# A change to a kernel

A Trainium2 kernel in Tile. Each change is traced through the code before it is run; then its result is given, and at the end why.

## The inputs

From the reference program:

~~~python
D_MODEL = 1024
BATCH = 1
SEQ = 512
DEPTH = 2
CHUNK = 64
EPS = 1e-6
HEAD_DIM = 64
H_A = D_MODEL // (2 * HEAD_DIM)
A_PREV_CHUNKS = 8
MAX_REL_DIST = 256
H_B = D_MODEL // (2 * HEAD_DIM)
H_B_KV = H_B // 4
B_WINDOW = 128
B_PREV_CHUNKS = B_WINDOW // CHUNK
ATTN_PROJ = 3 * H_A * HEAD_DIM + H_B * HEAD_DIM + 2 * H_B_KV * HEAD_DIM
D_INNER = 2 * D_MODEL
SSM_HEAD_DIM = 64
SSM_HEADS = D_INNER // SSM_HEAD_DIM
SSM_GROUPS = 4
SSM_STATE = 128
SSM_CONV = 4
SSD_CHUNK = 64
SSM_CONV_CH = D_INNER + 2 * SSM_GROUPS * SSM_STATE
SSM_PROJ = D_INNER + SSM_CONV_CH + SSM_HEADS
D_FF = ((8 * D_MODEL // 3 + 127) // 128) * 128
FFN_CONV = 3
kernel_name = "chunk_causal_hybrid_attn_ssd_convffn"
_drawn_inputs = setup_inputs
def setup_inputs(seed: int = 0) -> dict:
    key = jax.random.key(seed)
    ks = jax.random.split(key, 24)
    n_even, n_odd = (DEPTH + 1) // 2, DEPTH // 2
    nrm = lambda k, shape, scale: jax.random.normal(k, shape, jnp.float32) * scale
    dt0 = jnp.exp(jax.random.uniform(ks[15], (n_odd, SSM_HEADS), jnp.float32,
                                     np.log(1e-3), np.log(1e-1)))
    return {
        "x": nrm(ks[0], (BATCH, SEQ, D_MODEL), 1.0),
        "norm_mix": 1.0 + nrm(ks[1], (DEPTH, D_MODEL), 0.05),
        "norm_ffn": 1.0 + nrm(ks[2], (DEPTH, D_MODEL), 0.05),
        "attn_w_in": nrm(ks[3], (n_even, D_MODEL, ATTN_PROJ), D_MODEL ** -0.5),
        "attn_w_out": nrm(ks[4], (n_even, (H_A + H_B) * HEAD_DIM, D_MODEL), ((H_A + H_B) * HEAD_DIM) ** -0.5),
        "relpos_table": nrm(ks[5], (n_even, H_A, 2 * MAX_REL_DIST + 1), 0.2),
        "q_norm_a": 1.0 + nrm(ks[6], (n_even, HEAD_DIM), 0.05),
        "k_norm_a": 1.0 + nrm(ks[7], (n_even, HEAD_DIM), 0.05),
        "q_norm_b": 1.0 + nrm(ks[8], (n_even, HEAD_DIM), 0.05),
        "k_norm_b": 1.0 + nrm(ks[9], (n_even, HEAD_DIM), 0.05),
        "sinks": nrm(ks[10], (n_even, H_B), 0.5),
        "ssm_w_in": nrm(ks[11], (n_odd, D_MODEL, SSM_PROJ), D_MODEL ** -0.5),
        "ssm_conv_w": nrm(ks[12], (n_odd, SSM_CONV, SSM_CONV_CH), SSM_CONV ** -0.5),
        "ssm_conv_b": nrm(ks[13], (n_odd, SSM_CONV_CH), 0.02),
        "ssm_dt_bias": dt0 + jnp.log(-jnp.expm1(-dt0)),
        "ssm_a_log": jnp.log(jax.random.uniform(ks[14], (n_odd, SSM_HEADS), jnp.float32, 1.0, 16.0)),
        "ssm_d": 1.0 + nrm(ks[16], (n_odd, SSM_HEADS), 0.1),
        "ssm_norm": 1.0 + nrm(ks[17], (n_odd, D_INNER), 0.05),
        "ssm_w_out": nrm(ks[18], (n_odd, D_INNER, D_MODEL), D_INNER ** -0.5),
        "ffn_w_in": nrm(ks[19], (DEPTH, D_MODEL, 2 * D_FF), D_MODEL ** -0.5),
        "ffn_conv_w": nrm(ks[20], (DEPTH, FFN_CONV, D_FF), FFN_CONV ** -0.5),
        "ffn_conv_b": nrm(ks[21], (DEPTH, D_FF), 0.02),
        "ffn_w_out": nrm(ks[22], (DEPTH, D_FF, D_MODEL), D_FF ** -0.5),
    }
def setup_inputs(seed=0):
    import zlib
    import numpy as np
    out = dict(_drawn_inputs(seed))
    spreads = {}
    factors = {'q_norm_a': 8.0,
     'k_norm_a': 8.0,
     'q_norm_b': 5.695,
     'k_norm_b': 4.854,
     'sinks': 3.01,
     'ssm_conv_b': 2.855,
     'ffn_conv_b': 3.706,
     'relpos_table': 3.413}
    for name, (base, spread) in spreads.items():
        noise = np.random.default_rng([zlib.crc32(name.encode()), seed]).standard_normal(out[name].shape)
        drawn = base * np.exp(spread * noise) if base else spread * noise
        out[name] = __import__('jax').numpy.asarray(drawn.astype(out[name].dtype))
    for name, factor in factors.items():
        out[name] = (out[name] * factor).astype(out[name].dtype)
    return out
~~~

## The kernel

This version passes the check below.

~~~python
from contextlib import ExitStack
from itertools import islice
import concourse.bass as bass
import concourse.tile as tile
from concourse import mybir
from concourse._compat import with_exitstack
F32 = mybir.dt.float32
F32R = mybir.dt.float32r
I32 = mybir.dt.int32
AF = mybir.ActivationFunctionType
ALU = mybir.AluOpType
AX = mybir.AxisListType
P = 128
S = 512
NT = S // P
KD = 8
NF = 22
FPARTS = ((0, 8), (8, 16), (16, 22))
EPS = 1e-6
NEG = -1e30
C_NM = (0, 8)
C_NF = (16, 24)
C_FW = (32, 32 + 88)
C_SW = 208
C_SNW = 328
C_SD = 344
C_QK = 360
C_DTB = 364
C_ALOG = 365
C_SINK = 366
NPAR = 374
BUFS = {"s": 46, "d": 6, "c": 14}
@with_exitstack
def trunk(ctx: ExitStack, tc: tile.TileContext, xin, w_ai, w_ao_b, w_ao_a, relp, w_si, w_so,
          w_fi, w_fo_a, w_fo_b, par, cst, out):
    nc = tc.nc
    con = ctx.enter_context(tc.tile_pool(name="con", bufs=1))
    sp = ctx.enter_context(tc.tile_pool(name="sp", bufs=1))
    wp = ctx.enter_context(tc.tile_pool(name="wp", bufs=4))
    sm = ctx.enter_context(tc.tile_pool(name="sm", bufs=12))
    dp = ctx.enter_context(tc.tile_pool(name="dp", bufs=1, space=bass.MemoryType.DRAM))
    ps = ctx.enter_context(tc.tile_pool(name="ps", bufs=3, space=bass.MemoryType.PSUM))
    ps2 = ctx.enter_context(tc.tile_pool(name="ps2", bufs=2, space=bass.MemoryType.PSUM))
    uid = [0]
    def nm(s):
        uid[0] += 1
        return f"{s}{uid[0]}"
    def slot(dt=F32, tag="s"):
        return sp.tile([P, S], dt, tag=tag, bufs=BUFS[tag], name=nm(tag))
    def dslot():
        return slot(tag="d")
    def cslot():
        return slot(tag="c")
    def mmps():
        return ps.tile([P, S], F32, tag="mm", name=nm("mm"))
    def axps():
        return ps.tile([P, S], F32, tag="ax", name=nm("ax"))
    def pops():
        return ps2.tile([P, S], F32, tag="po", name=nm("po"))
    def small(n):
        return sm.tile([P, 16], F32, tag="sm", name=nm("sm"))[:, :n]
    X = [con.tile([P, S], F32, tag=f"x{k}", name=f"x{k}") for k in range(KD)]
    pt = con.tile([P, NPAR], F32, name="pt")
    nc.scalar.dma_start(pt, par)
    ident = con.tile([P, P], F32, name="ident")
    tri = con.tile([P, P], F32, name="tri")
    nc.scalar.dma_start(ident, cst[:, 0:P])
    nc.scalar.dma_start(tri, cst[:, P:2 * P])
    ones = con.tile([P, P], F32, name="ones")
    nc.gpsimd.memset(ones, 1.0)
    nc.vector.tensor_scalar(pt[:, C_FW[0]:C_SNW], pt[:, C_FW[0]:C_SNW], 0.5, None, ALU.mult)
    nc.vector.tensor_scalar(pt[:, C_QK:C_QK + 1], pt[:, C_QK:C_QK + 1], 0.125, None, ALU.mult)
    nc.vector.tensor_scalar(pt[:, C_QK + 2:C_QK + 3], pt[:, C_QK + 2:C_QK + 3], 0.125, None, ALU.mult)
    def col(c):
        return pt[:, c:c + 1]
    def wload(src, n=1024):
        raw = wp.tile([P, 1024], F32, tag="wr", name=nm("wr"))
        h = wp.tile([P, 1024], F32R, tag="wh", name=nm("wh"))
        lo = wp.tile([P, 1024], F32R, tag="wl", name=nm("wl"))
        nc.sync.dma_start(raw[:, :n], src)
        nc.scalar.copy(h[:, :n], raw[:, :n])
        nc.vector.tensor_tensor(lo[:, :n], raw[:, :n], h[:, :n].bitcast(F32), ALU.subtract)
        return h, lo
    def mm3(dst, quads, start=True, stop=True):
        seq = [(q[0], q[2]) for q in quads] + [(q[1], q[2]) for q in quads] + [(q[0], q[3]) for q in quads]
        n = len(seq)
        for i, (a, b) in enumerate(seq):
            nc.tensor.matmul(dst, a, b, start=start and i == 0, stop=stop and i == n - 1)
    def split_scaled(src, g):
        h = slot(F32R)
        lo = slot(F32R)
        nc.scalar.activation(h, src, AF.Copy, scale=g)
        nc.vector.scalar_tensor_tensor(lo, src, g, h.bitcast(F32), ALU.mult, ALU.subtract)
        return h, lo
    def rsqrt(v, n):
        y, t = small(n), small(n)
        yi = y.bitcast(I32)
        nc.vector.tensor_scalar(yi, v.bitcast(I32), 1, None, ALU.logical_shift_right)
        nc.vector.tensor_scalar(yi, yi, -1, 0x5F3759DF, ALU.mult, ALU.add)
        for i in range(3):
            nc.vector.tensor_tensor(t, y, y, ALU.mult)
            nc.vector.scalar_tensor_tensor(t, t, -0.5, v, ALU.mult, ALU.mult)
            nc.vector.scalar_tensor_tensor(y, t, 1.5, y, ALU.add, ALU.mult)
        return y
    class Sq:
        def __init__(self, n, pool):
            self.acc, self.i, self.n, self.pool = None, 0, n, pool
        def add(self, src):
            sq = dslot()
            if self.pool == "squares":
                nc.gpsimd.tensor_tensor(sq, src, src, ALU.mult)
            else:
                nc.scalar.activation(sq, src, AF.Square)
            self.i += 1
            if self.acc is None:
                self.acc = sq
            else:
                eng = nc.gpsimd if self.pool == "adds" and self.i < self.n else nc.vector
                dst = dslot()
                eng.tensor_tensor(dst, self.acc, sq, ALU.add)
                self.acc = dst
        def rstd(self, n):
            tp = axps()
            for t in range(NT):
                nc.tensor.transpose(tp[:, t * P:(t + 1) * P], self.acc[:, t * P:(t + 1) * P], ident)
            ss = small(NT)
            nc.vector.tensor_reduce(ss, tp.rearrange("p (t c) -> p t c", t=NT), AX.X, ALU.add)
            v = small(NT)
            nc.vector.tensor_scalar(v, ss, 1.0 / n, EPS, ALU.mult, ALU.add)
            return rsqrt(v, NT)
        def rows(self, r):
            d = dslot()
            nc.vector.tensor_tensor(
                d.rearrange("p (t c) -> p t c", t=NT), ident.unsqueeze(1).to_broadcast([P, NT, P]),
                r.unsqueeze(2).to_broadcast([P, NT, P]), ALU.mult)
            bp = axps()
            for t in range(NT):
                nc.tensor.matmul(bp[:, t * P:(t + 1) * P], ones, d[:, t * P:(t + 1) * P], start=True, stop=True)
            R = slot()
            nc.scalar.copy(R, bp)
            return R
    class Operand:
        def __init__(self, g0, pool="adds"):
            self.g0, self.h, self.l, self.sq = g0, [None] * KD, [None] * KD, Sq(KD, pool)
        def take(self, k):
            self.h[k], self.l[k] = split_scaled(X[k], col(self.g0 + k))
            self.sq.add(X[k])
    def accumulate(m, acc, nxt=None):
        nc.vector.tensor_tensor(X[m], X[m], acc, ALU.add)
        if nxt is not None:
            nxt.take(m)
    def store(m):
        nc.sync.dma_start(out[m], X[m])
    def weave(a, ta, b, tb):
        pa = pb = 0.0
        da = db = False
        while not (da and db):
            if not da and (db or pa / ta <= pb / tb):
                c = next(a, None)
                da = c is None
                pa += c or 0.0
            else:
                c = next(b, None)
                db = c is None
                pb += c or 0.0
    def chain(*gens):
        for g in gens:
            yield from g
    def attention(op, nxt, w0):
        r = con.tile([P, NT], F32, name="ra")
        nc.vector.tensor_copy(r, op.sq.rstd(1024))
        r2 = con.tile([P, NT], F32, name="ra2")
        nc.vector.scalar_tensor_tensor(r2, r, 1.0 / 64, r, ALU.mult, ALU.mult)
        nsink = con.tile([P, 8], F32, name="nsink")
        nc.vector.tensor_scalar(nsink, pt[:, C_SINK:C_SINK + 8], -1.0, None, ALU.mult)
        dist = con.tile([P, 256], F32, name="dist")
        nc.sync.dma_start(dist, cst[:, 2 * P:2 * P + 256])
        def proj(grp):
            w = w0 if grp == 0 else [wload(w_ai[grp, i]) for i in range(2)]
            for t in range(NT):
                u = mmps()[:, :256]
                ts = slice(t * P, (t + 1) * P)
                hs = [(op.h[k][:, ts], op.l[k][:, ts], w[k // 4][0][:, (k % 4) * 256:(k % 4 + 1) * 256],
                       w[k // 4][1][:, (k % 4) * 256:(k % 4 + 1) * 256]) for k in range(KD)]
                seq = [(a, c) for a, b, c, d in hs] + [(a, d) for a, b, c, d in hs] + [(b, c) for a, b, c, d in hs]
                for i, (a, b) in enumerate(seq):
                    nc.tensor.matmul(u, a, b, start=i == 0, stop=i == len(seq) - 1)
                yield t, u
        def raw_heads(u, nh, t, ss):
            c = dslot()[:, :nh * 64]
            nc.scalar.copy(c, u)
            sq = dslot()[:, :nh * 64]
            nc.scalar.activation(sq, c, AF.Square)
            nc.vector.tensor_reduce(ss[:, t * nh:(t + 1) * nh], sq.rearrange("p (h d) -> p h d", h=nh), AX.X, ALU.add)
            return c
        def head_scales(ss, nh):
            n = NT * nh
            v = small(n)
            ex = lambda a: a.unsqueeze(2).to_broadcast([P, NT, nh])
            w3 = lambda a: a.rearrange("p (t h) -> p t h", t=NT)
            nc.vector.tensor_tensor(w3(v), w3(ss), ex(r2), ALU.mult)
            nc.vector.tensor_scalar(v, v, EPS, None, ALU.add)
            f = rsqrt(v, n)
            nc.vector.tensor_tensor(w3(f), w3(f), ex(r), ALU.mult)
            return f
        def turn(qn, b):
            tp = axps()
            for t in range(NT):
                nc.tensor.transpose(tp[:, t * P:(t + 1) * P], qn[t][:, b * P:(b + 1) * P], ident)
            return tp
        HALF = (slice(0, 64), slice(64, P))
        def split_half(dst, src, g, i, lo, lo_rows):
            own = HALF[i]
            nc.scalar.activation(dst[own, :], src[own, :], AF.Copy, scale=g[own, :])
            nc.vector.scalar_tensor_tensor(lo[lo_rows, :], src[own, :], g[own, :], dst[own, :].bitcast(F32),
                                           ALU.mult, ALU.subtract)
        def queries(qn, g):
            res = []
            for b in range(2):
                tp = turn(qn, b)
                for i in range(2):
                    q = slot(F32R)
                    split_half(q, tp, g, i, q, HALF[1 - i])
                    res.append(q)
            return res
        def keys(kn, g):
            hi, lo = [], []
            for b in range(2):
                tp = turn(kn, b)
                kl = slot(F32R)
                for i in range(2):
                    kh = slot(F32R)
                    split_half(kh, tp, g, i, kl, HALF[i])
                    nc.scalar.activation(kh[HALF[1 - i], :], tp[HALF[i], :], AF.Copy, scale=g[HALF[i], :])
                    hi.append(kh)
                lo.append(kl)
            return hi, lo
        def keys_shared(kn, g):
            hi, lo = [], []
            for b in range(2):
                tp = turn(kn, b)
                h, rem = slot(F32R), slot(F32R)
                nc.scalar.activation(h, tp, AF.Copy, scale=g)
                nc.vector.scalar_tensor_tensor(rem, tp, g, h.bitcast(F32), ALU.mult, ALU.subtract)
                hi.append(h)
                lo.append(rem)
            return hi, lo
        def kv_b(res):
            raw, vs, kn = [], [], []
            ss = small(2 * NT)
            for t, u in proj(0):
                raw.append(raw_heads(u[:, :P], 2, t, ss))
                if t == 0:
                    vt = slot()
                v = vt[:, t * P:(t + 1) * P]
                nc.scalar.activation(v, u[:, P:256], AF.Copy, scale=r[:, t:t + 1])
                vs.append(v)
            f = head_scales(ss, 2)
            for t in range(NT):
                q = dslot()[:, :256]
                nc.vector.tensor_tensor(
                    q.rearrange("p (h e d) -> p h e d", h=2, e=2),
                    raw[t].rearrange("p (h d) -> p h d", h=2).unsqueeze(2).to_broadcast([P, 2, 2, 64]),
                    f[:, 2 * t:2 * t + 2].unsqueeze(2).unsqueeze(3).to_broadcast([P, 2, 2, 64]), ALU.mult)
                kn.append(q)
            res["vb"] = vs
            def late():
                res["kb"] = keys_shared(kn, col(C_QK + 3))
            return late
        def scores(i, q, kh, kl, p, k0, width, bias, init, sink):
            own = HALF[i]
            full = max(width, 256)
            sc = axps()
            ts, ks = slice(p * P, (p + 1) * P), slice(k0, k0 + full)
            nc.tensor.matmul(sc[:, :full], q[:, ts], kh[:, ks], start=True, stop=False)
            nc.tensor.matmul(sc[:, :full], q[own, ts], kl[own, ks], start=False, stop=True)
            sc = sc[:, :width]
            e = cslot()[:, :width]
            st = small(4)
            nc.vector.tensor_tensor_reduce(e, sc, bias, -1.0, init, ALU.add, ALU.min, st[:, 0:1])
            nc.scalar.activation(e, e, AF.Exp, bias=st[:, 0:1], scale=-1.0, accum_out=st[:, 1:2])
            if sink is not None:
                nc.scalar.activation(st[:, 2:3], sink, AF.Exp, bias=st[:, 0:1], scale=1.0)
                nc.vector.tensor_tensor(st[:, 1:2], st[:, 1:2], st[:, 2:3], ALU.add)
            nc.vector.reciprocal(st[:, 3:4], st[:, 1:2])
            nc.vector.tensor_scalar(e, e, st[:, 3:4], None, ALU.mult)
            return e
        def flip(e, width):
            tp = axps()[:, :width]
            for b in range(width // P):
                nc.tensor.transpose(tp[:, b * P:(b + 1) * P], e[:, b * P:(b + 1) * P], ident)
            pT = cslot()[:, :width]
            nc.scalar.copy(pT, tp)
            return pT
        def finish_pair(po):
            h = slot(F32R)
            lo = slot(F32R)
            nc.scalar.copy(h, po)
            nc.vector.tensor_tensor(lo, po, h.bitcast(F32), ALU.subtract)
            return h, lo
        def pv(po, units, p, kts, vap):
            n = len(kts)
            for j, kt in enumerate(kts):
                for i in range(2):
                    nc.tensor.matmul(po[i * 64:(i + 1) * 64, p * P:(p + 1) * P], vap(i, kt),
                                     units[i][:, j * P:(j + 1) * P], start=j == 0, stop=j == n - 1)
        def heads(outs, score_fn, span, vap):
            units = [(j, p) for j in range(2) for p in range(NT)]
            n = len(units)
            es, fl, po = {}, {}, None
            for x in range(n + 2):
                if x < n:
                    es[x] = [score_fn(units[x][0], i, units[x][1]) for i in range(2)]
                    yield 1.0
                if 1 <= x <= n:
                    fl[x - 1] = [flip(e, span(units[x - 1][1])[1] * P) for e in es.pop(x - 1)]
                    yield 1.0
                if x >= 2:
                    j, p = units[x - 2]
                    if p == 0:
                        po = pops()
                    k0, w = span(p)
                    pv(po, fl.pop(x - 2), p, range(k0, k0 + w), lambda i, kt: vap(j, i, kt))
                    if p == NT - 1:
                        outs.append(finish_pair(po))
                    yield 1.0
        def heads_b(outs, q, k, vs, half):
            bias = {}
            def score(j, i, p):
                h = half * 4 + j * 2 + i
                if p == 0:
                    bias[i] = cslot()[:, :256]
                    nc.gpsimd.tensor_scalar(bias[i], dist, -(2.0 ** -(h + 1)), None, ALU.mult)
                k0, n = span(p)
                return scores(i, q[2 * j + i], k[0][half], k[1][half], p, k0 * P, n * P, bias[i][:, 256 - n * P:],
                              nsink[:, h:h + 1], col(C_SINK + h))
            def span(p):
                return max(0, p - 1), min(2, p + 1)
            return heads(outs, score, span, lambda j, i, kt: vs[kt][:, half * 64:(half + 1) * 64])
        def heads_a(outs, q, k, vs, half):
            bias = {}
            def score(j, i, p):
                h = half * 4 + j * 2 + i
                if p == 0:
                    bias[i] = cslot()
                    nc.sync.dma_start(bias[i], relp[h])
                    nc.gpsimd.memset(bias[i][0:64, 448:512], NEG)
                n = (p + 1) * P
                return scores(i, q[2 * j + i], k[0][2 * j + i], k[1][j], p, 0, n, bias[i][:, S - n:], 1e30, None)
            return heads(outs, score, lambda p: (0, p + 1),
                         lambda j, i, kt: vs[kt][:, (j * 2 + i) * 64:(j * 2 + i + 1) * 64])
        def out_part(w_src, nk, per, o, last):
            for c in range(KD // per):
                wh, wl = wload(w_src[c])
                for mi in range(per):
                    m = c * per + mi
                    acc = mmps()
                    quads = []
                    for k in range(nk):
                        s0 = k * per * P + mi * P
                        quads.append((wh[:, s0:s0 + P], wl[:, s0:s0 + P], o[k][0], o[k][1]))
                    mm3(acc, quads)
                    accumulate(m, acc, nxt if last else None)
                    yield 0.65 * nk
        def qk_parts(res, grps, late=None):
            for name, grp, gcol in grps:
                raw, vs = [], []
                ss = small(4 * NT) if gcol is not None else None
                for t, u in proj(grp):
                    if gcol is None:
                        if t % 2 == 0:
                            vt = slot()
                        v = vt[:, t % 2 * 256:(t % 2 + 1) * 256]
                        nc.scalar.activation(v, u, AF.Copy, scale=r[:, t:t + 1])
                        vs.append(v)
                    else:
                        raw.append(raw_heads(u, 4, t, ss))
                    if t == 2 and late is not None:
                        late()
                        late = None
                    yield 2.6
                if gcol is None:
                    res[name] = vs
                    continue
                f = head_scales(ss, 4)
                for t in range(NT):
                    w = raw[t].rearrange("p (h d) -> p h d", h=4)
                    nc.vector.tensor_tensor(w, w, f[:, 4 * t:4 * t + 4].unsqueeze(2).to_broadcast([P, 4, 64]), ALU.mult)
                def late(name=name, raw=raw, gcol=gcol):
                    res[name] = (queries if name[0] == "q" else keys)(raw, gcol)
            if late is not None:
                late()
        def run(gen):
            for _ in gen:
                pass
        gq, gk = col(C_QK), col(C_QK + 1)
        gqb = col(C_QK + 2)
        d = {}
        oB, oA0, oA1 = [], [], []
        run(qk_parts(d, [("q0", 1, gqb)], kv_b(d)))
        weave(heads_b(oB, d["q0"], d["kb"], d["vb"], 0), 24, qk_parts(d, [("q1", 2, gqb), ("qa0", 3, gq)]), 8 * 2.6)
        weave(heads_b(oB, d["q1"], d["kb"], d["vb"], 1), 24,
              qk_parts(d, [("ka0", 4, gk), ("va0", 5, None)]), 8 * 2.6)
        weave(heads_a(oA0, d["qa0"], d["ka0"], d["va0"], 0), 24,
              qk_parts(d, [("qa1", 6, gq), ("ka1", 7, gk), ("va1", 8, None)]), 12 * 2.6)
        weave(heads_a(oA1, d["qa1"], d["ka1"], d["va1"], 1), 24,
              chain(out_part(w_ao_b, 4, 2, oB, False), out_part(w_ao_a[0], 2, 4, oA0, False)), 24 * 1.3 * 0.9)
        run(out_part(w_ao_a[1], 2, 4, oA1, True))
    def ffn(layer, op, nxt):
        R = op.sq.rows(op.sq.rstd(1024))
        cw = C_FW[layer]
        G = [None] * NF
        def dense(src):
            wh, wl = wload(src)
            acc = mmps()
            mm3(acc, [(wh[:, k * P:(k + 1) * P], wl[:, k * P:(k + 1) * P], op.h[k], op.l[k]) for k in range(KD)])
            return acc
        def in_tile(f):
            g = dslot()
            nc.vector.tensor_tensor(g, dense(w_fi[layer, f, 0]), R, ALU.mult)
            c = dslot()
            nc.scalar.activation(c, g, AF.Identity, bias=col(cw + 4 * f + 3), scale=col(cw + 4 * f + 2))
            for j, sh in ((1, 1), (0, 2)):
                nc.vector.scalar_tensor_tensor(c[:, sh:], g[:, :S - sh], col(cw + 4 * f + j), c[:, sh:],
                                               ALU.mult, ALU.add)
            th = dslot()
            nc.scalar.activation(th, c, AF.Tanh)
            nc.vector.scalar_tensor_tensor(c, th, 1.0, c, ALU.add, ALU.mult)
            u = dslot()
            nc.vector.tensor_tensor(u, dense(w_fi[layer, f, 1]), R, ALU.mult)
            nc.vector.tensor_tensor(u, u, c, ALU.mult)
            h = slot(F32R)
            lo = slot(F32R)
            nc.scalar.copy(h, u)
            nc.vector.tensor_tensor(lo, u, h.bitcast(F32), ALU.subtract)
            G[f] = (h, lo)
        def out_tile(p, m):
            f0, f1 = FPARTS[p]
            n = (f1 - f0) * P
            wh, wl = wload(w_fo_a[layer, p, m] if p < 2 else w_fo_b[layer, m], n)
            acc = mmps()
            mm3(acc, [(wh[:, i * P:(i + 1) * P], wl[:, i * P:(i + 1) * P], *G[f0 + i]) for i in range(f1 - f0)])
            if p < 2:
                accumulate(m, acc)
            else:
                accumulate(m, acc, nxt)
                if nxt is None:
                    store(m)
        for f in range(0, 9):
            in_tile(f)
        for m in range(KD):
            out_tile(0, m)
        for f in range(9, 17):
            in_tile(f)
        for m in range(4):
            out_tile(1, m)
        for f in range(17, 22):
            in_tile(f)
        for m in range(4, KD):
            out_tile(1, m)
        for m in range(KD):
            out_tile(2, m)
    def ssd(op, nxt):
        R = op.sq.rows(op.sq.rstd(1024))
        xh, xl = [], []
        def normalise(k0, k1):
            for k in range(k0, k1):
                xn = dslot()
                nc.vector.scalar_tensor_tensor(xn, X[k], col(op.g0 + k), R, ALU.mult, ALU.mult)
                h = slot(F32R)
                lo = slot(F32R)
                nc.scalar.copy(h, xn)
                nc.vector.tensor_tensor(lo, xn, h.bitcast(F32), ALU.subtract)
                xh.append(h)
                xl.append(lo)
        def dense(i, h, lo):
            wh, wl = wload(w_si[i])
            acc = mmps()
            mm3(acc, [(wh[:, k * P:(k + 1) * P], wl[:, k * P:(k + 1) * P], h[k], lo[k]) for k in range(KD)])
            return acc
        def cst128(name):
            return con.tile([P, P], F32, name=name)
        def conv(i, ti, early=False):
            if early:
                g = dslot()
                nc.vector.tensor_tensor(g, dense(i, op.h, op.l), R, ALU.mult)
            else:
                g = dense(i, xh, xl)
            w0 = C_SW + 5 * ti
            c = slot()
            nc.scalar.activation(c, g, AF.Identity, bias=col(w0 + 4), scale=col(w0 + 3))
            for sh in (1, 2, 3):
                nc.vector.scalar_tensor_tensor(c[:, sh:], g[:, :S - sh], col(w0 + 3 - sh), c[:, sh:],
                                               ALU.mult, ALU.add)
            th = dslot()
            nc.scalar.activation(th, c, AF.Tanh)
            nc.vector.scalar_tensor_tensor(c, th, 1.0, c, ALU.add, ALU.mult)
            return c
        a_neg = con.tile([P, 1], F32, name="a_neg")
        nc.scalar.activation(a_neg, col(C_ALOG), AF.Exp)
        nc.vector.tensor_scalar(a_neg, a_neg, -1.0, None, ALU.mult)
        raw = dense(0, op.h, op.l)
        v = con.tile([P, P], F32, name="v")
        for c in range(NT):
            cs = slice(32 * c, 32 * c + 32)
            nc.vector.tensor_tensor(v[cs, :], raw[cs, c * P:(c + 1) * P], R[cs, c * P:(c + 1) * P], ALU.mult)
        dtok, acs, elast, ew = cst128("dtok"), cst128("acs"), cst128("elast"), cst128("ew")
        scr = dp.tile([P, P], F32, name="scr")
        ta = con.tile([P, S], F32, name="ta")
        e, s2, q, da = (ta[:, i * P:(i + 1) * P] for i in range(4))
        def softplus():
            nc.vector.tensor_scalar(v, v, col(C_DTB), None, ALU.add)
            nc.scalar.activation(e, v, AF.Abs)
            nc.scalar.activation(e, e, AF.Exp, scale=-1.0)
            nc.vector.tensor_scalar(q, e, 2.0, None, ALU.add)
            nc.vector.reciprocal(q, q)
            nc.vector.tensor_tensor(e, e, q, ALU.mult)
            nc.vector.tensor_tensor(s2, e, e, ALU.mult)
            nc.vector.tensor_scalar(q, s2, 1.0 / 13, None, ALU.mult)
            for b in (11, 9, 7, 5, 3):
                nc.vector.scalar_tensor_tensor(q, q, 1.0 / b, s2, ALU.add, ALU.mult)
            nc.vector.scalar_tensor_tensor(q, q, 1.0, e, ALU.add, ALU.mult)
            nc.vector.tensor_scalar(v, v, 0.0, None, ALU.max)
            nc.vector.scalar_tensor_tensor(v, q, 2.0, v, ALU.mult, ALU.add)
            nc.vector.tensor_scalar(da, v, a_neg, None, ALU.mult)
        def dt_turn():
            tp = axps()
            nc.tensor.transpose(tp[:, 0:P], v, ident)
            nc.tensor.transpose(tp[:, P:2 * P], da, ident)
            nc.scalar.copy(dtok, tp[:, 0:P])
            nc.scalar.copy(s2, tp[:, P:2 * P])
        def dt_sums():
            cp = axps()
            nc.tensor.matmul(cp[:, 0:P], tri, s2, start=True, stop=True)
            nc.tensor.matmul(cp[:, P:2 * P], s2, tri, start=True, stop=True)
            nc.tensor.matmul(cp[:, 2 * P:3 * P], ones, s2, start=True, stop=True)
            nc.scalar.copy(q, cp[:, P:2 * P])
            nc.sync.dma_start(scr, q)
            nc.scalar.copy(acs, cp[:, 0:P])
            nc.scalar.activation(elast, cp[:, 2 * P:3 * P], AF.Exp)
            nc.vector.tensor_tensor(ew, cp[:, 2 * P:3 * P], acs, ALU.subtract)
            nc.scalar.activation(ew, ew, AF.Exp)
        def gate(i):
            u = dense(i, xh, xl)
            z = slot()
            nc.scalar.activation(z, u, AF.Tanh, scale=0.5)
            nc.vector.scalar_tensor_tensor(z, z, 1.0, u, ALU.add, ALU.mult)
            return z
        v8 = lambda a, n: a.rearrange("p (h c) -> p h c", h=n)
        def scan_fns(g, bT, cT, xs):
            def ahead(c):
                cs = slice(c * P, (c + 1) * P)
                hc = c * 32 + g * 8
                bc = []
                for hf in range(2):
                    b = cslot()
                    src = scr[hc + 4 * hf:hc + 4 * hf + 4, :]
                    nc.sync.dma_start(b, bass.AP(tensor=src.tensor, offset=src.offset, ap=[[0, P], [1, S]]))
                    bc.append(b)
                m = axps()
                nc.tensor.matmul(m[:, 0:P], bT[:, cs], cT[:, cs], start=True, stop=True)
                nc.tensor.transpose(m[:, P:2 * P], bT[:, cs], ident)
                cb = cslot()
                nc.vector.tensor_tensor(cb[:, 0:P], m[:, 0:P], tri, ALU.mult)
                nc.scalar.copy(cb[:, P:2 * P], m[:, P:2 * P])
                xt = axps()
                for j in range(4):
                    nc.tensor.transpose(xt[:, j * P:(j + 1) * P], xs[j][:, cs], ident)
                xdt = cslot()
                nc.vector.tensor_tensor(v8(xdt, 8), v8(xt, 8),
                                        dtok[:, hc:hc + 8].unsqueeze(2).to_broadcast([P, 8, 64]), ALU.mult)
                mt, ce = [], []
                for hf in range(2):
                    hs = hc + 4 * hf
                    t = cslot()
                    for i in range(4):
                        nc.scalar.activation(t[:, i * P:(i + 1) * P], bc[hf][:, i * P:(i + 1) * P], AF.Relu,
                                             bias=acs[:, hs + i:hs + i + 1], scale=-1.0)
                    nc.scalar.activation(t, t, AF.Exp, scale=-1.0)
                    nc.vector.tensor_tensor(v8(t, 4), v8(t, 4),
                                            cb[:, 0:P].unsqueeze(1).to_broadcast([P, 4, P]), ALU.mult)
                    mt.append(t)
                    if c > 0:
                        nc.scalar.activation(bc[hf], bc[hf], AF.Exp)
                        nc.vector.tensor_tensor(v8(bc[hf], 4), v8(bc[hf], 4),
                                                cT[:, cs].unsqueeze(1).to_broadcast([P, 4, P]), ALU.mult)
                        ce.append(bc[hf])
                return cb, xdt, mt, ce
            def step(c, state, cb, xdt, mt, ce):
                cs = slice(c * P, (c + 1) * P)
                hc = c * 32 + g * 8
                new = None
                if c < NT - 1:
                    xw = cslot()
                    nc.vector.tensor_tensor(v8(xw, 8), v8(xdt, 8),
                                            ew[:, hc:hc + 8].unsqueeze(2).to_broadcast([P, 8, 64]), ALU.mult)
                    sps = axps()
                    nc.tensor.matmul(sps, cb[:, P:2 * P], xw, start=True, stop=True)
                    new = cslot()
                    if state is None:
                        nc.scalar.copy(new, sps)
                    else:
                        nc.vector.tensor_tensor(v8(new, 8), v8(state, 8),
                                                elast[:, hc:hc + 8].unsqueeze(2).to_broadcast([P, 8, 64]), ALU.mult)
                        nc.vector.tensor_tensor(new, new, sps, ALU.add)
                yp = pops()
                for j in range(4):
                    for i in range(2):
                        h = 2 * j + i
                        nc.tensor.matmul(yp[i * 64:(i + 1) * 64, j * P:(j + 1) * P], xdt[:, h * 64:(h + 1) * 64],
                                         mt[h // 4][:, (h % 4) * P:(h % 4 + 1) * P], start=True, stop=c == 0)
                    if c > 0:
                        for i in range(2):
                            h = 2 * j + i
                            nc.tensor.matmul(yp[i * 64:(i + 1) * 64, j * P:(j + 1) * P],
                                             state[:, h * 64:(h + 1) * 64],
                                             ce[h // 4][:, (h % 4) * P:(h % 4 + 1) * P], start=False, stop=True)
                for j in range(4):
                    nc.vector.scalar_tensor_tensor(xs[j][:, cs], xs[j][:, cs], col(C_SD + 4 * g + j),
                                                   yp[:, j * P:(j + 1) * P], ALU.mult, ALU.add)
                return new
            return ahead, step
        def scan(ahead, step, prev):
            state = None
            for c in range(1, NT + 1):
                cur = None
                if c < NT:
                    cur = ahead(c)
                    yield 1.0
                state = step(c - 1, state, *prev)
                yield 1.0
                prev = cur
        def gated(g, ys, zs, res):
            sq = Sq(4, None)
            for j in range(4):
                nc.vector.scalar_tensor_tensor(ys[j], ys[j], 0.5, zs[j], ALU.mult, ALU.mult)
                sq.add(ys[j])
            yield 1.0
            r = sq.rstd(512)
            yield 1.0
            Rg = sq.rows(r)
            yield 1.0
            for j in range(4):
                nc.vector.scalar_tensor_tensor(ys[j], ys[j], col(C_SNW + 4 * g + j), Rg, ALU.mult, ALU.mult)
                h = slot(F32R)
                lo = slot(F32R)
                nc.scalar.copy(h, ys[j])
                nc.vector.tensor_tensor(lo, ys[j], h.bitcast(F32), ALU.subtract)
                res.append((h, lo))
            yield 1.0
        def out_part(g, y, last):
            for c in range(4):
                wh, wl = wload(w_so[g, c])
                for mi in range(2):
                    m = 2 * c + mi
                    acc = mmps()
                    mm3(acc, [(wh[:, k * 256 + mi * P:k * 256 + mi * P + P],
                               wl[:, k * 256 + mi * P:k * 256 + mi * P + P], *y[k]) for k in range(4)])
                    accumulate(m, acc, nxt if last else None)
                    yield 2.6
        def convs(g, res):
            i0 = 1 + 10 * g
            for n, ti in enumerate([16 + g, 20 + g] + [4 * g + j for j in range(4)]):
                res.append(conv(i0 + n, ti))
                yield 5.2
        def first_convs(res):
            after = (lambda: normalise(0, 4), lambda: normalise(4, KD), softplus, dt_turn, dt_sums, lambda: None)
            for n, ti in enumerate((16, 20, 0, 1, 2, 3)):
                res.append(conv(1 + n, ti, n < 4))
                after[n]()
        def gates(g, res):
            for j in range(4):
                res.append(gate(1 + 10 * g + 6 + j))
                yield 5.2
        def begin(g, cvs, res):
            ahead, step = scan_fns(g, cvs[0], cvs[1], cvs[2:])
            res.extend([ahead, step, ahead(0)])
            yield 1.0
        cv = [[] for _ in range(4)]
        first_convs(cv[0])
        sc = []
        for _ in begin(0, cv[0], sc):
            pass
        zs = [[] for _ in range(4)]
        zg = [gates(g, zs[g]) for g in range(4)]
        yn, rest = None, None
        for g in range(4):
            nsc = []
            fill, cost = [zg[g]], 15.6
            if g == 0:
                cost = 20.8
            if g < 3:
                fill += [convs(g + 1, cv[g + 1]), begin(g + 1, cv[g + 1], nsc)]
                cost += 32.2
            if g > 0:
                rest = out_part(g - 1, yn, False)
                fill.append(rest if g < 3 else islice(rest, 4))
                cost += 20.8 if g < 3 else 10.4
            weave(scan(*sc), 7, chain(*fill), cost)
            yn = []
            ahead_fill = islice(zg[g + 1], 1) if g < 3 else rest
            weave(ahead_fill, 5.2 if g < 3 else 10.4, gated(g, cv[g][2:], zs[g], yn), 4)
            sc = nsc
        for _ in out_part(3, yn, True):
            pass
    op = Operand(C_NM[0], pool="squares")
    w0 = []
    for k in range(KD):
        if k % 4 == 0:
            w0.append(wload(w_ai[0, k // 4]))
        nc.sync.dma_start(X[k], xin[k])
        op.take(k)
    n1 = Operand(C_NF[0])
    attention(op, n1, w0)
    n2 = Operand(C_NM[1])
    ffn(0, n1, n2)
    n3 = Operand(C_NF[1])
    ssd(n2, n3)
    ffn(1, n3, None)
def _layout(inp):
    import numpy as np
    a = {k: np.asarray(v) for k, v in inp.items()}
    c = np.ascontiguousarray
    d = {}
    d["xin"] = c(a["x"][0].T).reshape(8, 128, 512)
    w = a["attn_w_in"][0]
    spans = [(2048, 2304), (1536, 1792), (1792, 2048), (0, 256), (512, 768), (1024, 1280),
             (256, 512), (768, 1024), (1280, 1536)]
    d["w_ai"] = c(np.stack([
        w[:, s:e].reshape(2, 4, 128, 256).transpose(0, 2, 1, 3).reshape(2, 128, 1024) for s, e in spans]))
    w = a["attn_w_out"][0].reshape(8, 128, 1024)
    d["w_ao_b"] = c(w[4:8].reshape(4, 128, 4, 256).transpose(2, 1, 0, 3).reshape(4, 128, 1024))
    d["w_ao_a"] = c(w[0:4].reshape(2, 2, 128, 2, 512).transpose(0, 3, 2, 1, 4).reshape(2, 2, 128, 1024))
    rel = np.arange(128)[:, None] - np.arange(512)[None, :] + 384
    d["relp"] = c(a["relpos_table"][0][:, np.minimum(rel, 256) + 256])
    w = a["ssm_w_in"][0]
    order = [np.tile(np.arange(5120, 5152), 4)]
    for g in range(4):
        order.append(4096 + 128 * g + np.arange(128))
        order.append(4608 + 128 * g + np.arange(128))
        for j in range(4):
            order.append(2048 + 512 * g + 128 * j + np.arange(128))
        for j in range(4):
            order.append(512 * g + 128 * j + np.arange(128))
    w = w[:, np.concatenate(order)]
    d["w_si"] = c(w.reshape(8, 128, 41, 128).transpose(2, 1, 0, 3).reshape(41, 128, 1024))
    w = a["ssm_w_out"][0].reshape(4, 4, 128, 4, 256)
    d["w_so"] = c(w.transpose(0, 3, 2, 1, 4).reshape(4, 4, 128, 1024))
    w = a["ffn_w_in"].reshape(2, 8, 128, 2, 22, 128)
    d["w_fi"] = c(w.transpose(0, 4, 3, 2, 1, 5).reshape(2, 22, 2, 128, 1024))
    w = a["ffn_w_out"]
    d["w_fo_a"] = c(w[:, :2048].reshape(2, 2, 8, 128, 8, 128).transpose(0, 1, 4, 3, 2, 5).reshape(2, 2, 8, 128, 1024))
    d["w_fo_b"] = c(w[:, 2048:].reshape(2, 6, 128, 8, 128).transpose(0, 3, 2, 1, 4).reshape(2, 8, 128, 768))
    cols = lambda v: v.reshape(-1, 128).T
    par = [cols(a["norm_mix"][0]), cols(a["norm_mix"][1]), cols(a["norm_ffn"][0]), cols(a["norm_ffn"][1])]
    for i in range(2):
        taps = [cols(a["ffn_conv_w"][i, j]) for j in range(3)] + [cols(a["ffn_conv_b"][i])]
        par.append(np.stack(taps, axis=2).reshape(128, 88))
    taps = [cols(a["ssm_conv_w"][0, j]) for j in range(4)] + [cols(a["ssm_conv_b"][0])]
    par.append(np.stack(taps, axis=2).reshape(128, 120))
    par.append(cols(a["ssm_norm"][0]))
    par.append(cols(np.repeat(a["ssm_d"][0], 64)))
    for n in ("q_norm_a", "k_norm_a", "q_norm_b", "k_norm_b"):
        par.append(np.tile(a[n][0], 2)[:, None])
    par.append(np.tile(a["ssm_dt_bias"][0], 4)[:, None])
    par.append(np.tile(a["ssm_a_log"][0], 4)[:, None])
    par.append(np.tile(a["sinks"][0][None, :], (128, 1)))
    d["par"] = c(np.concatenate(par, axis=1))
    i = np.arange(128)
    col = np.arange(256)
    dist = np.abs(128 + i[:, None] - col[None, :]).astype(np.float32)
    dist[:64, 192:] = 1e30
    dist[64:, :64] = 1e30
    d["cst"] = c(np.concatenate([np.eye(128, dtype=np.float32),
                                 (i[:, None] <= i[None, :]).astype(np.float32), dist], axis=1))
    return d
_ORDER = ["xin", "w_ai", "w_ao_b", "w_ao_a", "relp", "w_si", "w_so", "w_fi", "w_fo_a", "w_fo_b", "par", "cst"]
def kernel(**inputs):
    import numpy as np
    import concourse.bacc as bacc
    from concourse.bass_utils import run_bass_kernel_spmd
    nc = bacc.Bacc("TRN2", target_bir_lowering=False, num_devices=1)
    arrays, args = {}, []
    laid = _layout(inputs)
    for name in _ORDER:
        arr = laid[name]
        arrays[f"in_{name}"] = arr
        args.append(nc.dram_tensor(f"in_{name}", arr.shape, mybir.dt.from_np(arr.dtype), kind="ExternalInput").ap())
    args.append(nc.dram_tensor("out_xt", (8, 128, 512), F32, kind="ExternalOutput").ap())
    with tile.TileContext(nc) as tc:
        trunk(tc, *args)
    res = run_bass_kernel_spmd(nc, [arrays], core_ids=[0])
    y = res.results[0]["out_xt"]
    return np.ascontiguousarray(y.reshape(1024, 512).T)[None]
~~~

## The check

Each version is built for the chip and then run in the instruction-level simulator with its race detector on. The run must end, and the outputs must be finite and agree with the reference within bounds. A version can fail by a data race, a semaphore race, a deadlock, NaN or inf, wrong values, a read of memory that it has not written, or a refusal by the build. The simulator fills memory that was never written with NaN and refuses most reads of bytes that still belong to an earlier tile. Tile gives a tile its slot at its first write; tiles of one tag take their slots in the order in which the code first writes them, while other ready work may be reordered; a deadlock over slots is found when the kernel is built. The race detector takes semaphore waits and drains, with what follows from them, as order. Queue order serves between TensorE's matmuls and transposes, except in the row-tile case below; on another engine it does not order a compute instruction's write after an earlier compute instruction's read, whatever the distance. It also counts as data races, when nothing orders them, two engines on one PSUM bank and 32-partition quadrant, reads included; two matmuls from different row tiles of one tiling mode into one bank and quadrant; and two Pool instructions in which different Q7 cores both read or both write the same 16 partitions, the cores being counted from each operand's start partition. A wait on an engine's compute instruction covers its earlier compute instructions. Most reads of SBUF or PSUM bytes last written under another tensor's name are refused, padding included.

## Change 1, to the kernel above

~~~diff
--- before.py
+++ after.py
@@ -29,7 +29,15 @@
 C_ALOG = 365
 C_SINK = 366
 NPAR = 374
-BUFS = {"s": 46, "d": 6, "c": 14}
+BUFS = {"s": 42, "d": 6, "c": 12}
+LAG = 1
+HOLD = 4
+LATE = 2
+EARLY = 5
+PSB = (4, 3, 1)
+NB = (3, 6, 6)
+SM=12
+RTAIL=0.9
 @with_exitstack
 def trunk(ctx: ExitStack, tc: tile.TileContext, xin, w_ai, w_ao_b, w_ao_a, relp, w_si, w_so,
           w_fi, w_fo_a, w_fo_b, par, cst, out):
@@ -37,10 +45,10 @@
     con = ctx.enter_context(tc.tile_pool(name="con", bufs=1))
     sp = ctx.enter_context(tc.tile_pool(name="sp", bufs=1))
     wp = ctx.enter_context(tc.tile_pool(name="wp", bufs=4))
-    sm = ctx.enter_context(tc.tile_pool(name="sm", bufs=12))
+    sm = ctx.enter_context(tc.tile_pool(name="sm", bufs=SM))
     dp = ctx.enter_context(tc.tile_pool(name="dp", bufs=1, space=bass.MemoryType.DRAM))
-    ps = ctx.enter_context(tc.tile_pool(name="ps", bufs=3, space=bass.MemoryType.PSUM))
-    ps2 = ctx.enter_context(tc.tile_pool(name="ps2", bufs=2, space=bass.MemoryType.PSUM))
+    ps = ctx.enter_context(tc.tile_pool(name="ps", bufs=1, space=bass.MemoryType.PSUM))
+    ps2 = ctx.enter_context(tc.tile_pool(name="ps2", bufs=PSB[2], space=bass.MemoryType.PSUM))
     uid = [0]
     def nm(s):
         uid[0] += 1
@@ -52,9 +60,9 @@
     def cslot():
         return slot(tag="c")
     def mmps():
-        return ps.tile([P, S], F32, tag="mm", name=nm("mm"))
+        return ps.tile([P, S], F32, tag="mm", bufs=PSB[0], name=nm("mm"))
     def axps():
-        return ps.tile([P, S], F32, tag="ax", name=nm("ax"))
+        return ps.tile([P, S], F32, tag="ax", bufs=PSB[1], name=nm("ax"))
     def pops():
         return ps2.tile([P, S], F32, tag="po", name=nm("po"))
     def small(n):
@@ -74,9 +82,9 @@
     def col(c):
         return pt[:, c:c + 1]
     def wload(src, n=1024):
-        raw = wp.tile([P, 1024], F32, tag="wr", name=nm("wr"))
-        h = wp.tile([P, 1024], F32R, tag="wh", name=nm("wh"))
-        lo = wp.tile([P, 1024], F32R, tag="wl", name=nm("wl"))
+        raw = wp.tile([P, 1024], F32, tag="wr", bufs=NB[0], name=nm("wr"))
+        h = wp.tile([P, 1024], F32R, tag="wh", bufs=NB[1], name=nm("wh"))
+        lo = wp.tile([P, 1024], F32R, tag="wl", bufs=NB[2], name=nm("wl"))
         nc.sync.dma_start(raw[:, :n], src)
         nc.scalar.copy(h[:, :n], raw[:, :n])
         nc.vector.tensor_tensor(lo[:, :n], raw[:, :n], h[:, :n].bitcast(F32), ALU.subtract)
@@ -308,19 +316,19 @@
             units = [(j, p) for j in range(2) for p in range(NT)]
             n = len(units)
             es, fl, po = {}, {}, None
-            for x in range(n + 2):
+            for x in range(n + LAG + 1):
                 if x < n:
                     es[x] = [score_fn(units[x][0], i, units[x][1]) for i in range(2)]
                     yield 1.0
-                if 1 <= x <= n:
-                    fl[x - 1] = [flip(e, span(units[x - 1][1])[1] * P) for e in es.pop(x - 1)]
+                if 0 <= x - LAG < n:
+                    fl[x - LAG] = [flip(e, span(units[x - LAG][1])[1] * P) for e in es.pop(x - LAG)]
                     yield 1.0
-                if x >= 2:
-                    j, p = units[x - 2]
+                if x - LAG - 1 >= 0:
+                    j, p = units[x - LAG - 1]
                     if p == 0:
                         po = pops()
                     k0, w = span(p)
-                    pv(po, fl.pop(x - 2), p, range(k0, k0 + w), lambda i, kt: vap(j, i, kt))
+                    pv(po, fl.pop(x - LAG - 1), p, range(k0, k0 + w), lambda i, kt: vap(j, i, kt))
                     if p == NT - 1:
                         outs.append(finish_pair(po))
                     yield 1.0
@@ -375,7 +383,7 @@
                         vs.append(v)
                     else:
                         raw.append(raw_heads(u, 4, t, ss))
-                    if t == 2 and late is not None:
+                    if t == LATE and late is not None:
                         late()
                         late = None
                     yield 2.6
@@ -404,7 +412,7 @@
         weave(heads_a(oA0, d["qa0"], d["ka0"], d["va0"], 0), 24,
               qk_parts(d, [("qa1", 6, gq), ("ka1", 7, gk), ("va1", 8, None)]), 12 * 2.6)
         weave(heads_a(oA1, d["qa1"], d["ka1"], d["va1"], 1), 24,
-              chain(out_part(w_ao_b, 4, 2, oB, False), out_part(w_ao_a[0], 2, 4, oA0, False)), 24 * 1.3 * 0.9)
+              chain(out_part(w_ao_b, 4, 2, oB, False), out_part(w_ao_a[0], 2, 4, oA0, False)), 24 * 1.3 * RTAIL)
         run(out_part(w_ao_a[1], 2, 4, oA1, True))
     def ffn(layer, op, nxt):
         R = op.sq.rows(op.sq.rstd(1024))
@@ -666,7 +674,7 @@
         def first_convs(res):
             after = (lambda: normalise(0, 4), lambda: normalise(4, KD), softplus, dt_turn, dt_sums, lambda: None)
             for n, ti in enumerate((16, 20, 0, 1, 2, 3)):
-                res.append(conv(1 + n, ti, n < 4))
+                res.append(conv(1 + n, ti, n < EARLY))
                 after[n]()
         def gates(g, res):
             for j in range(4):
@@ -694,7 +702,7 @@
                 cost += 32.2
             if g > 0:
                 rest = out_part(g - 1, yn, False)
-                fill.append(rest if g < 3 else islice(rest, 4))
+                fill.append(rest if g < 3 else islice(rest, HOLD))
                 cost += 20.8 if g < 3 else 10.4
             weave(scan(*sc), 7, chain(*fill), cost)
             yn = []
~~~

### Trace

1. The diff, hunk by hunk.
   - `BUFS`: tag "s" 46 to 42, tag "c" 14 to 12, and new constants.
   - Pools: `sm` takes `SM` = 12 as before. `ps` takes its bufs per tag, and `ps2` takes 1.
   - `mmps` gets 4 banks, `axps` 3, `po` 1.
   - `wload`: "wr" 4 to 3, "wh" and "wl" 4 to 6.
   - `heads`: the lag is written with `LAG` = 1.
   - `LATE` = 2, `RTAIL` = 0.9 and `HOLD` = 4 stand for the old literals.
   - `EARLY` = 5: one more `conv` reads `op.h`, `op.l` and `R`.

2. Space. Each "s" or "c" slot is 2048 bytes per partition and each weight slot 4096.
   - "s" loses 4 × 2048 = 8192 and "c" loses 2 × 2048 = 4096.
   - The weight slots go from 12 to 15, which adds 12288.
   - The net is 0 bytes, so the SBUF total is that of the version that builds.
   - PSUM is 4 + 3 + 1 = 8 banks. The Trainium skill's PSUM page gives 8 banks of 2 KiB per partition, and each [128, 512] fp32 tile fills one. It fits.

3. `heads` with LAG = 1. `range(n + 2)` is the old range. The flip runs for 0 <= x-1 < 8, that is x = 1..8, and `pv` from x >= 2. First trip x = 0 scores only; x = 4 scores 4, flips 3, does pv 2; x = 9 does pv 7. Identical to before.

4. `EARLY`. For n = 4 the code calls `conv(5, 2, True)`.
   - `dense(5, op.h, op.l)` times `R` gives the normalised product, with the gain already in `op.h`. The scale is right.
   - Writers: `split_scaled` writes `op.h` and `op.l`, and `rows` writes `R`, all before.
   - "s" slots live at n = 4: 16 (op) + 1 (R) + 16 (xh, xl) + 5 = 38, under 42. This closes.

5. Does "s" = 42 hold in attention? In the third weave, when `ka1` is made, the live tiles are op 16, va0 2, oB 8, oA0 2, qa1 4, va1 2, ka1 6 = 40. It fits.

6. Does "s" = 42 hold in `ffn`?
   - After f = 20: 16 (op) + 1 (R) + 13 × 2 (G[8..20]) = 43, one above 42, so `lo` of f = 20 must wait.
   - The last readers of `op.h` are the matmuls of f = 21. They need only "wr", "wh", "wl" and "mm" slots, and none of those waits on `lo`.
   - They may go ahead and free 16 slots. This is a stall only.

7. "s" in `ssd`. At g = 1, `convs(2)` brings 16 + 6 + 4 + 8 + 6 = 40. It fits.

8. `po` with one bank. Only one user is open at a time: `finish_pair`, or the `scalar_tensor_tensor` into `xs[j][:, cs]`, reads it before the next is written, and those reads need no `po` slot. This closes.

9. Does "c" = 12 hold in attention? The live tiles are bias 2, es[x] 2, es[x-1] 2, fl[x-2] 2, and one new flip: 9. It closes.

10. Does "c" = 12 hold in `scan`? `ahead(c)` first writes, in order, b0, b1, cb, xdt, t0, t1. With `ahead(1)` holding 6 and the state 1, t1 of `ahead(2)` is number 13. The `yp` matmuls of step 1 read existing tiles and need no "c" slot. Moved ahead, they free the two `mt` and two `ce` tiles. On its own this resolves.

11. Where does `begin(g + 1, ...)` fall? Take g = 1.
   - cost = 15.6 + 32.2 + 20.8 = 68.6.
   - `zg[1]` has 3 gates left because `islice(zg[g + 1], 1)` took one: 15.6. Six convs add 31.2, so pb = 46.8 and pb/tb = 0.682.
   - scan has ta = 7. At pa = 4 the ratio 0.571 lets scan run; at pa = 5 the ratio 0.714 lets `begin` run.
   - The five yields are ahead(1), step(0), ahead(2), step(1), ahead(3). So `ahead(0)` of group 2 is written before `step(2)` of group 1.

12. Counting "c" at that place, with every permitted reordering taken:
   - After the `yp` matmuls of step(2) run early, `ahead(2)` keeps cb and xdt. xdt is read by `xw` of step(2), and cb by `nc.tensor.matmul(sps, cb[:, P:2 * P], xw, ...)`. That is 2.
   - The state from step(1) is read by `nc.vector.tensor_tensor(v8(new, 8), v8(state, 8), ...)` of step(2). That is 1.
   - `ahead(3)`: its cb is freed after the `mt` products, since step(3) has no `sps`. It keeps b0, b1 (as `ce`), xdt, t0, t1. That is 5, for a total of 8.
   - Group 2 `ahead(0)` then takes b0, b1, cb, xdt, for a total of 12. Its t0 is the 13th.

13. Can one of the twelve be freed without t0?
   - b0 of group 2 is read by the Relu activations that write t0, b1 by those that write t1, and cb by both products. xdt of group 2 waits for its step.
   - cb, xdt and the state of group 1 wait for `xw` and `new` of step(2). Both are "c" tiles first written after t0 and t1 in the code.
   - `ahead(3)` tiles wait for the `yp` matmuls of step(3). Those with `start=False` read the state `new` of step(2), not yet placed.
   - Could the `mt` matmuls of step(3) run alone? The j = 1 matmuls with `start=True` follow the j = 0 state matmuls in the same bank. The PSUM page says that `first_mm` clears the bits of the whole bank on the quadrants written, so this order has to stand, and both `mt` tiles stay held.
   - No tile is freed, and the wait is a cycle.

14. Against the old constant: with 14 slots, 8 + 4 = 12, t0 makes 13, b0 is then released, and t1, `xw` and `new` follow. The old count fits and 12 does not. g = 2 has the same cost and the same position.

15. Weighing. Steps 2 to 10 give no refusal, wrong value or race. Steps 11 to 13 give a slot cycle on tag "c" that does not depend on timing, because first writes of one tag keep code order. The forecast is that the build finds a deadlock over slots before anything runs. The remaining doubt is whether the builder moves the `mt` matmuls of step(3) past the state ones.

Verdict before the run: it deadlocks (chance of passing: 8 in 100).

### Result

The version deadlocked.

~~~text
DeadlockException: Deadlock detected!
Tile c1453_7383 (needed by I-7384, InstActivation from kernel.py::585) is waiting for a slot of tag 'c' of pool 'sp' (bufs=12); all of that tag's slots are held by c1400_7080, c1402_7088, c1419_7190, c1433_7292, c1434_7294, c1438_7307, c1439_7309, c1440_7318, c1447_7366, c1448_7368, c1450_7373, c1452_7381.
Tile mm1552_7921 (needed by I-7922, InstMatmult from kernel.py::96) is waiting for a slot of tag 'mm' of pool 'ps' (bufs=4); all of that tag's slots are held by mm1519_7726, mm1524_7760, mm1533_7813, mm1538_7847.
Tile wh1609_8267 (needed by I-8270, InstTensorCopy from kernel.py::89) is waiting for a slot of tag 'wh' of pool 'wp' (bufs=6); all of that tag's slots are held by wh1550_7916, wh1556_7955, wh1566_8022, wh1572_8061, wh1586_8135, wh1600_8205.
Tile wr1624_8389 (needed by I-8392, InstDMACopy from kernel.py::88) is waiting for a slot of tag 'wr' of pool 'wp' (bufs=3); all of that tag's slots are held by wr1608_8266, wr1613_8300, wr1619_8355.
If the tiles on a line above must be live at the same time, raise bufs= for their tag or give some of them another tag.
  line 798, in kernel: with tile.TileContext(nc) as tc:
~~~

## Trying a fix

Steps 11 to 13 found it: the message's twelve holders are their twelve tiles, from c1400_7080 to c1452_7381, and c1453_7383 is t0, the 13th. The mm, wh and wr lines are likely queues behind it. One more "c" slot starts the releases; "s" can pay its space.

~~~diff
--- before.py
+++ after.py
@@ -30,5 +30,5 @@
 C_SINK = 366
 NPAR = 374
-BUFS = {"s": 42, "d": 6, "c": 12}
+BUFS = {"s": 41, "d": 6, "c": 13}
 LAG = 1
 HOLD = 4
~~~

With 13, t0 is placed, its Relu activations release b0 for t1, and b1 then makes room for xw. The sps matmul releases group 1's cb and xw, so new follows. SBUF is unchanged. Tag "s" peaks at 40 in attention and ssd. In ffn the 43 tiles now leave h and lo of f = 20 waiting, while f = 21's matmuls can still release op. That reordering, or a miscounted lifetime, is the remaining risk. Chance of passing: 82 in 100.

The patched version passed the check.

The pass confirms that 13 "c" slots break this cycle and that the kernel completes with 41 "s" slots; it tests neither number alone, and the patched version was not run on a chip. The patch cures the fault. With one "s" slot fewer, h of f = 20 in `ffn` now has to wait for a release as well as lo. It gives back one of the two "c" slots that the change cut, takes one more from "s", and keeps the new weight and PSUM buffering.

## Why change 1 failed

The deciding rule comes from the check's text: tiles of one tag are first written in the order in which the code writes them. So `xw` and `new` of `step(2)` cannot take a "c" slot before t0 of the next group. The same weave stands in the kernel before the change, where 14 slots protected it.

On a chip. The build stops while the instructions are being ordered, so no program exists and nothing reaches a chip.

The trace in hindsight. The forecast of a deadlock was right. Steps 11 and 12 decided it, and they hold: the order of `begin` and the count of twelve agree with the message. The result settles the doubt left in step 15: c1439 and c1440 are among the holders, so the `mt` tiles of `step(3)` had not been released. The message does not print the group, but counting the code's `nm` calls gives the name c1400 to the cb of `ahead(2)` at g = 1. Step 14 compares 12 with 14 only; the patched version shows that 13 is enough beside 41 "s" slots. That version also got through `ffn` with one "s" slot fewer than step 6 counted with, so the wait found there is no deadlock.

To carry over. When a tag's `bufs` is cut in a kernel whose generators are woven, run the weave's ratios to find which first writes precede the step that frees the oldest tiles, and count the live tiles at that point; here one iteration ahead and the next group's start overlapped.
